# A change to a kernel

A Trainium2 kernel in raw Bass. Each change is traced through the code before it is run; then its result is given, and at the end why.

## The inputs

From the reference program:

~~~python
D_MODEL = 1024
BATCH = 1
SEQ = 1024
DEPTH = 1
DEC_BATCH = 8
DEC_SEQ = 16
PAST_LEN = 256
CHUNK = 64
MIX_W = D_MODEL // 2
HEAD_DIM = 64
LRU_BLOCKS = MIX_W // HEAD_DIM
LRU_BD = MIX_W // LRU_BLOCKS
LRU_CONV = 4
LRU_C = 8.0
SWA_HEADS = MIX_W // HEAD_DIM
SWA_KV = max(1, SWA_HEADS // 4)
WINDOW = 128
WINDOW_CHUNKS = WINDOW // CHUNK
RWKV_HEADS = MIX_W // HEAD_DIM
RWKV_HD = HEAD_DIM
W_LORA = 64
A_LORA = 64
G_LORA = 128
RWKV_COLS = 3 * MIX_W + W_LORA + A_LORA + G_LORA
RWKV_SPLITS = [MIX_W, 2 * MIX_W, 3 * MIX_W, 3 * MIX_W + W_LORA, 3 * MIX_W + W_LORA + A_LORA]
N_BRANCH = 3
SWA_COLS = (SWA_HEADS + 2 * SWA_KV) * HEAD_DIM
IN_COLS = 2 * MIX_W + SWA_COLS + RWKV_COLS + N_BRANCH * D_MODEL
IN_SPLITS = [MIX_W, 2 * MIX_W, 2 * MIX_W + SWA_COLS, 2 * MIX_W + SWA_COLS + RWKV_COLS]
N_MEM = 256
X_HEADS = 4
X_HD = D_MODEL // X_HEADS
D_FF = 11 * D_MODEL // 4
FFN_CONV = 3
RMS_EPS = 1e-6
GN_EPS = 64e-5
NEG = -1e30
~~~

The reference program's inputs, by name, type and shape:

~~~text
x_prompt: float32 [1, 1024, 1024]
x_sample: float32 [8, 16, 1024]
mem_prompt: float32 [1, 256, 1024]
state_lru_conv: float32 [1, 8, 3, 512]
state_lru_h: float32 [1, 8, 512]
cache_swa_k: float32 [1, 8, 128, 2, 64]
cache_swa_v: float32 [1, 8, 128, 2, 64]
state_rwkv_shift: float32 [1, 8, 1, 1792]
state_rwkv: float32 [1, 8, 8, 64, 64]
cache_mem_k: float32 [1, 8, 256, 4, 256]
cache_mem_v: float32 [1, 8, 256, 4, 256]
state_ffn_conv: float32 [1, 8, 2, 5632]
norm_mix: float32 [1, 1024]
w_in: float32 [1, 1024, 6656]
b_gate: float32 [1, 3, 1024]
lru_conv_w: float32 [1, 4, 512]
lru_conv_b: float32 [1, 512]
lru_gate_w: float32 [1, 2, 8, 64, 64]
lru_gate_b: float32 [1, 2, 512]
lru_lambda: float32 [1, 512]
swa_sink: float32 [1, 8]
rwkv_mu: float32 [1, 1792]
rwkv_w0: float32 [1, 512]
rwkv_w2: float32 [1, 64, 512]
rwkv_a0: float32 [1, 512]
rwkv_a2: float32 [1, 64, 512]
rwkv_g2: float32 [1, 128, 512]
rwkv_k_k: float32 [1, 512]
rwkv_k_a: float32 [1, 512]
rwkv_r_k: float32 [1, 8, 64]
rwkv_ln_w: float32 [1, 512]
rwkv_ln_b: float32 [1, 512]
w_branch: float32 [1, 3, 512, 1024]
w_out: float32 [1, 1024, 1024]
norm_x: float32 [1, 1024]
norm_mem: float32 [1, 1024]
w_xq: float32 [1, 1024, 1024]
w_mem_kv: float32 [1, 1024, 2048]
w_xo: float32 [1, 1024, 1024]
norm_ffn: float32 [1, 1024]
w_up: float32 [1, 1024, 5632]
ffn_conv_w: float32 [1, 3, 5632]
w_down: float32 [1, 2816, 1024]
norm_final: float32 [1024]
~~~

## The kernel

This version passes the check below. Parts that the changes do not touch are left out, as marked.

~~~python
from contextlib import ExitStack
import numpy as np
import concourse.bass as bass
from concourse import mybir
F32 = mybir.dt.float32
F32R = mybir.dt.float32r
ALU = mybir.AluOpType
ACT = mybir.ActivationFunctionType
AX = mybir.AxisListType
P = 128
D = 1024
KD = D // P
SEQ = 1024
NB, NS = 8, 16
T = SEQ + NB * NS
TC = 384
NTC = T // TC
TT = T // P
MIX = 512
KM = MIX // P
NH, HD = 8, 64
CH = 64
NCH = SEQ // CH
FF = 2816
KF = FF // P
NMEM = 256
XH, XHD = 4, 256
# ... lines 28 to 69 left out
    def sb(self, name, shape, dt=F32):
        return self.ctx.enter_context(self.nc.sbuf_tensor(f"{self.name}_{name}", shape, dt))
    def banks(self, n=8):
# ... lines 73 to 77 left out
class Product:
    def __init__(self, st, tag, kt, pairs, weights, xh, xl, banks, tc=TC, ntc=NTC, bufs=None):
        self.st, self.kt, self.pairs, self.w = st, kt, pairs, weights
        self.xh, self.xl, self.tc, self.ntc = xh, xl, tc, ntc
        self.bank = [banks[:ntc], banks[ntc:2 * ntc]]
        self.raw, self.hi, self.lo = bufs or Product.buffers(st, kt, tag)
# ... lines 84 to 89 left out
    def buffers(st, kt, tag):
        return tuple([st.sb(f"{tag}_{n}{s}", [P, kt, P], dt) for s in range(2)]
                     for n, dt in (("raw", F32), ("hi", F32R), ("lo", F32R)))
# ... lines 93 to 99 left out
    def split_hi(self, act, p, s):
# ... lines 101 to 103 left out
        act.copy(self.hi[s][:, 0:self.kt], self.raw[s][:, 0:self.kt]).then_inc(self.rounded, 1)
    def split_lo(self, dve, p, s):
        dve.wait_ge(self.rounded, p * 2 + (s + 1))
        dve.tensor_tensor(self.lo[s][:, 0:self.kt], self.raw[s][:, 0:self.kt],
# ... lines 108 to 124 left out
    def products(self, pe):
        def tile(p, s, wait):
# ... lines 127 to 129 left out
            passes = ((self.hi, self.xh), (self.lo, self.xh), (self.hi, self.xl))
# ... lines 131 to 143 left out
class Norm:
    def __init__(self, st, tag, xt, gain, xh, xl, ones, banks, tc=TC, ntc=NTC, kd=KD, bufs=None):
        self.xt, self.gain, self.xh, self.xl, self.ones, self.banks = xt, gain, xh, xl, ones, banks
# ... lines 147 to 155 left out
    def scalar(self, act):
# ... lines 157 to 163 left out
        for c in range(self.ntc):
            act.wait_ge(self.summed, self.kd * (c + 1))
            act.activation(self.rs[:, self.cols(c)], self.banks[c][:, 0:self.tc], ACT.Sqrt,
                           scale=1.0 / D, bias=self.eps[:, 0:1]).then_inc(self.rooted, 1)
        if self.xh is not None:
            for i in range(self.ntc * self.kd):
                c, k = divmod(i, self.kd)
                act.wait_ge(self.normed, i + 1)
                act.copy(self.xh[:, k, self.cols(c)], self.xn[:, i % 2, 0:self.tc]).then_inc(self.rounded, 1)
# ... lines 173 to 205 left out
def stage_in_projection(nc, env, io):
    with Stage(nc, "inproj") as st:
        banks = st.banks()
# ... lines 209 to 219 left out
        with nc.Block() as block:
# ... lines 221 to 232 left out
            def _(act):
# ... lines 234 to 237 left out
                def evac(p, s):
                    if not (isinstance(p, int) and p == 0):
                        act.wait_ge(stored[s], p * 16)
                    for c in range(NTC):
                        act.wait_ge(prod.ready, (p * 2 + s) * NTC + (c + 1))
                        act.copy(out[s][:, c * TC:(c + 1) * TC], prod.bank[s][c][:, 0:TC]).then_inc(prod.used, 1)
# ... lines 244 to 259 left out
def stage_lru(nc, env, io):
    with Stage(nc, "lru") as st:
        banks = st.banks()
# ... lines 263 to 269 left out
        S = st.sem
# ... lines 271 to 275 left out
        with nc.Block() as block:
# ... lines 277 to 304 left out
            def _(act):
# ... lines 306 to 308 left out
                act.activation(sp[:, 1], sp[:, 0], ACT.Exp, scale=-1.0).then_inc(S("e"), 1)
# ... lines 310 to 320 left out
                for ct in range(KM):
                    act.activation(a[:, ct], r[:, ct], ACT.Exp, scale=sp[:, 6, ct:ct + 1]).then_inc(S("a"), 1)
                    act.activation(m[:, ct], r[:, ct], ACT.Tanh, scale=sp[:, 5, ct:ct + 1]).then_inc(S("tanh"), 1)
# ... lines 324 to 391 left out
def stage_swa(nc, env, io):
    with Stage(nc, "swa") as st:
        banks = st.banks()
        q = st.sb("q", [P, 2, T // CH, 2, CH])
# ... lines 396 to 405 stand in the diff
        vc = st.sb("v_sample", [NK, NB, P])
        qm = st.sb("q_masked", [P, 4, NB, P])
        ss = st.sb("scores_sample", [P, NH, NK + 1])
        sst = st.sb("stat_sample", [P, 3, NH])
        pts = st.sb("probs_t_sample", [NK, NH, P])
        S = st.sem
        ident = env["mask"]("ident")
        SC = HD ** -0.5
        zt = io["z"]
        units = [(g, b) for g in range(2) for b in range(2)]
        with nc.Block() as block:
            @block.sync
            def _(eng):
                for ct in range(4):
                    eng.dma_start(q[:, ct // 2, :, ct % 2], zt[Z_Q + ct].rearrange("p (c t) -> p c t", t=CH)).then_inc(S("qkv_in"), 16)
# ... lines 421 to 431 left out
                eng.wait_ge(S("attended"), NCH)
                eng.wait_ge(S("sample_out"), 2)
                eng.dma_start(io["branch"][1], ob[:]).then_inc(S("stored"), 16)
                eng.wait_ge(S("stored"), 16 * 4)
            @block.gpsimd
            def _(pool):
                pool.memset(qm[:], 0.0).then_inc(S("q_zero"), 1)
                pool.wait_ge(S("q_zero"), 1)
                pool.wait_ge(S("qkv_in"), 16 * 9)
                for b in range(NB):
                    at = b * NS % CH
                    pool.tensor_copy(qm[:, :, b, b * NS:(b + 1) * NS].rearrange("p (g n) t -> p g n t", g=2),
                                     q[:, :, NCH + b * NS // CH, :, at:at + NS]).then_inc(S("q_masked"), 1)
                for n in range(2):
                    pool.tensor_copy(kc[:, n, :, 0:NS], k2[:, n, SEQ:T].rearrange("p (b s) -> p b s", b=NB)).then_inc(S("k_new"), 1)
# ... lines 447 to 454 stand in the diff
                    for g, b in units:
                        kk = k2[64 * b:64 * b + 64, 0 if b == g else 1, lo:lo + nk]
                        qq = q[64 * b:64 * b + 64, g, c].rearrange("p n t -> p (n t)")
                        mm = pe.matmul(bs[b][:, g * P:g * P + nk], qq, kk, start=True, stop=True, skip_group_check=True)
                    mm.then_inc(S("scores"), 1)
# ... lines 460 to 479 stand in the diff
                for h in range(NH):
                    g, b = h // 4, h % 2
                    for s in range(NB):
                        mm = pe.matmul(banks[6 + b][:, (h // 2) * NK:(h // 2 + 1) * NK], qm[64 * b:64 * b + 64, h // 2, s, :],
                                       kc[64 * b:64 * b + 64, 0 if b == g else 1, s, :], start=(s == 0), stop=(s == NB - 1),
                                       skip_group_check=True)
                mm.then_inc(S("scores_sample"), 1)
                pe.wait_ge(S("v_turned_copied"), NCH)
                for s in range(NB):
                    if s:
                        pe.wait_ge(S("v_sample_copied"), s)
                    pe.transpose(banks[2][0:NS, 0:P], v[:, SEQ + s * NS:SEQ + (s + 1) * NS], ident).then_inc(S("v_sample_turned"), 1)
                pe.wait_ge(S("probs_sample"), 1)
                for n in range(2):
                    pe.wait_ge(S("probs_t_sample") if n else S("probs_t"), n or NCH)
                    for h in range(4 * n, 4 * n + 4):
                        mm = pe.transpose(banks[3][0:NK, (h % 4) * P:(h % 4 + 1) * P], ss[:, h, 0:NK], ident)
# ... lines 497 to 499 left out
                pe.wait_ge(S("attended"), NCH)
                for g in range(2):
                    for b in range(2):
                        for s in range(NB):
                            mm = pe.matmul(banks[4 + g][64 * b:64 * b + 64, s * 2 * NS:(s + 1) * 2 * NS], vc[:, s, g * HD:(g + 1) * HD],
                                           pts[:, 4 * g + b:4 * g + b + 3:2, s * NS:(s + 1) * NS],
                                           start=True, stop=True, skip_group_check=True)
# ... lines 507 to 525 stand in the diff
                    act.copy(vc[0:NS, s, :], banks[2][0:NS, 0:P]).then_inc(S("v_sample_copied"), 1)
                act.wait_ge(S("centred_sample"), 1)
                act.activation(ss[:], ss[:], ACT.Exp).then_inc(S("exp_sample"), 1)
                for n in range(2):
                    act.wait_ge(S("probs_turned_sample"), n + 1)
                    act.copy(pts[:, 4 * n:4 * n + 4], banks[3][0:NK, :].rearrange("p (n t) -> p n t", n=4)).then_inc(S("probs_t_sample"), 1)
            @block.vector
            def _(dve):
# ... lines 534 to 536 left out
                    ins.then_inc(S("dve_step"), 1)
                    dve.wait_ge(S("dve_step"), steps[0])
                dve.wait_ge(S("qkv_in"), 16 * 9)
                for n, (g, b) in enumerate(units):
# ... lines 541 to 552 stand in the diff
                    dve.tensor_copy(x[:, :, P], sinkq[:]).then_inc(S("sink_put"), 1)
                    dve.wait_ge(S("scored"), 2 * c + 2)
                    dve.wait_ge(S("sink_put"), c + 1)
                    link(dve.tensor_reduce(z[:, 0], x[:, :, 0:nk], AX.X, ALU.max))
                    link(dve.tensor_tensor(z[:, 0], z[:, 0], sinkq[:], ALU.max))
                    m = z[:, 0].rearrange("p (n o) -> p n o", o=1)
# ... lines 559 to 578 stand in the diff
                link(dve.tensor_copy(ss[:, :, NK], sink[:]))
                link(dve.tensor_reduce(sst[:, 0], ss[:], AX.X, ALU.max))
                up = lambda x, n: x.rearrange("p (n o) -> p n o", o=1).broadcast_to([P, NH, n])
                dve.tensor_tensor(ss[:], ss[:], up(sst[:, 0], NK + 1), ALU.subtract).then_inc(S("centred_sample"), 1)
# ... lines 583 to 587 left out
                for g in range(2):
                    dve.tensor_copy(ob[:, 2 * g:2 * g + 2, SEQ:T].rearrange("p n (s t) -> p s n t", s=NB),
                                    banks[4 + g][:, 0:NB * 2 * NS].rearrange("p (s n t) -> p s n t", s=NB, n=2)).then_inc(S("sample_out"), 1)
def stage_rwkv(nc, env, io):
    with Stage(nc, "rwkv") as st:
        banks = st.banks()
# ... lines 594 to 612 left out
        MrbT, MrkT, TiT = ([two(f"{n}{i}", t4) for i in range(2)] for n in ("MrbT", "MrkT", "TT"))
# ... lines 614 to 620 left out
        S0bd, S0c = st.sb("state0_diag", [P, NB, KM, P]), st.sb("state0", [P, KM, NB, HD])
        X0T = Zm[0]
        Um = S0bd[:].rearrange("p b k v -> p b (k v)")
        S = st.sem
        mask, vec = env["mask"], env["vec"]
        ident, head = mask("ident"), mask("head")
# ... lines 627 to 633 left out
        heads = [(p, s, slice((2 * p + s) * HD, (2 * p + s + 1) * HD), slice(p * P, (p + 1) * P)) for p in range(KM) for s in range(2)]
        LAST = TT - 1
# ... lines 636 to 638 left out
        ROUNDS = range(-1, TT + 2)
        is_tile = lambda i: 0 <= i < TT
        def levels(t):
            return [n for n in (4, 8, 16, 32, 64) if n <= (CH if t < LAST else NS)] if is_tile(t) else []
        merges = [sum(len(levels(u)) for u in range(t)) for t in range(TT + 1)]
        written = lambda t: sum(4 * len(levels(u)) + 2 for u in range(t))
        with nc.Block() as block:
            @block.sync
            def _(eng):
                def load_z(u):
                    lo = u * P
                    first = 1 if u in (0, LAST) else 0
                    eng.dma_start(z[u % 2][:, :, first:P + 1], zt[Z_RW:Z_G, :, lo - 1 + first:lo + P].rearrange("n p t -> p n t")).then_inc(S(f"z_in{u % 2}"), 16)
# ... lines 652 to 677 left out
                eng.wait_ge(S("state"), NCH)
# ... lines 679 to 682 left out
                for slot in range(2):
                    eng.wait_ge(S(f"out_stored{slot}"), 16 * ((TT + 1 - slot) // 2))
            @block.gpsimd
            def _(pool):
# ... lines 687 to 732 left out
                for r in range(-1, TT + 3):
# ... lines 734 to 760 left out
                    if u < LAST:
                        pool.wait_ge(S("P"), 3 * u + 2)
                        pool.tensor_copy(pend[u % 3][:], Pp[:, :, CH - 1:P:CH]).then_inc(S("pend"), 1)
# ... lines 764 to 772 left out
            def _(act):
                def lora_inputs(u):
# ... lines 775 to 779 left out
                    act.copy(wl[64:128, :], zs(u)[64:128, 12, :]).then_inc(S("lora_in"), 1)
                def copy_u(b, c):
                    act.wait_ge(S("U"), 2 * b + c + 1)
                    act.copy(U[rows(c), :], banks[0][rows(c), :]).then_inc(S("U_copied"), 1)
                def copy_z(t, i):
                    for s in range(2):
                        act.wait_ge(S("Z"), 2 * (merges[t] + i) + s + 1)
                        act.copy(flat(Zm[s][:]), banks[2 + s][:]).then_inc(S("Z_copied"), 1)
                def copy_l(t, s):
                    act.wait_ge(S("grams"), 4 * t + 2 * s + 2)
                    act.copy(flat(L[s][:]), banks[2][:]).then_inc(S("L"), 1)
                def copy_tokens(u, n, dst):
# ... lines 792 to 794 left out
                    act.copy(dst[u % 3][:], banks[PREP][:]).then_inc(S("tok_copied"), 1)
                def sides(src, dst, ready, u):
# ... lines 797 to 799 left out
                    for s in range(2):
                        act.copy(dst[s][rows(s)], src[rows(s)]).then_inc(S("sides"), 1)
                def deviation2(n):
                    act.wait_ge(S("centred"), n + 1)
                    act.activation(dev2[:], OT[n % 2][:], ACT.Square).then_inc(S("dev2"), 1)
                def deviation(n):
                    act.wait_ge(S("var"), n + 1)
                    act.activation(flat(dev[:]), banks[1 if n < LAST else 2][:], ACT.Sqrt, scale=1.0 / HD,
                                   bias=env["eps"][:, 1:2]).then_inc(S("dev"), 1)
                act.wait_ge(S("zeros"), 6)
                for r in ROUNDS:
# ... lines 811 to 825 left out
                    if b == LAST:
                        act.wait_ge(S("X0T"), 1)
                        act.copy(flat(X0T[:]), banks[3][:]).then_inc(S("X0T_copied"), 1)
                        act.wait_ge(S("U"), NCH + 1)
                        act.copy(U[:], banks[6][:]).then_inc(S("U_copied"), 1)
# ... lines 831 to 841 left out
                    if prep:
# ... lines 843 to 845 left out
                        act.copy(GO[u % 4][:], bank4(PREP)).then_inc(S("g"), 1)
# ... lines 847 to 851 left out
                        act.activation(Pi[:], c_[:], ACT.Exp, scale=DEC).then_inc(S("P"), 1)
                        act.activation(Pp[:], c_[:], ACT.Exp, scale=-DEC).then_inc(S("P"), 1)
                        act.activation(Pv[:], cprev[:], ACT.Exp, scale=-DEC).then_inc(S("P"), 1)
# ... lines 855 to 870 left out
                    if is_tile(b):
# ... lines 872 to 874 left out
                        act.copy(OT[b % 2][:], bank4(7)).then_inc(S("o"), 1)
                    if norm:
                        act.wait_ge(S("normed"), n + 1)
                        for ct in range(KM):
                            o = OT[n % 2][:, ct]
                            act.activation(o, o, ACT.Identity, scale=vb1("rwkv_ln_w", ct), bias=vb1("rwkv_ln_b", ct)).then_inc(S("affine"), 1)
            @block.vector
            def _(dve):
# ... lines 883 to 906 left out
                def masked(t, s):
# ... lines 908 to 918 left out
                    tt(TiT[q][s][:], TiT[q][s][:], mb("ident"), ALU.add).then_inc(S("T"), 1)
                    dve.wait_ge(S("L"), 2 * t + s + 1)
                    link(tt(Ti[s][:], L[s][:], mb("off2"), ALU.mult))
                    tt(Ti[s][:], Ti[s][:], mb("ident"), ALU.add).then_inc(S("T"), 1)
# ... lines 923 to 926 left out
                for r in ROUNDS:
# ... lines 928 to 937 left out
                    if norm:
                        o = OT[n % 2]
                        dve.wait_ge(S("mean"), n + 1)
                        stt(out=flat(o[:]), in0=banks[0 if n < LAST else 3][:], scalar=-1.0 / HD, in1=flat(o[:]),
                            op0=ALU.mult, op1=ALU.add).then_inc(S("centred"), 1)
# ... lines 943 to 950 left out
                    if b == LAST:
                        dve.wait_ge(S("X"), NCH + 1)
                        tt(X[:], banks[4][:], Z1[b % 2][:], ALU.add).then_inc(S("X_added"), 1)
                        dve.wait_ge(S("U_copied"), NCH + 1)
                        for part, src in enumerate((U, Vt[b % 3])):
                            if part:
                                dve.wait_ge(S("S_update"), NCH + 1)
                            for s in range(NB):
                                dve.tensor_scalar(Um[:, s, :], src[:], env["sample_rows"][:, s:s + 1], None, ALU.mult).then_inc(S("row_masked"), 1)
                        dve.wait_ge(S("S_update"), NCH + 2)
# ... lines 961 to 1026 left out
            def _(pe):
# ... lines 1028 to 1043 left out
                def from_state(b, c):
# ... lines 1045 to 1051 left out
                    if b and c == 0:
                        pe.wait_ge(S("centred"), b)
# ... lines 1054 to 1113 left out
                def samples():
# ... lines 1115 to 1117 left out
                    pe.wait_ge(S("Z1_copied"), TT)
                    pe.wait_ge(S("T"), written(TT))
                    for p in range(KM):
                        for i in range(NB):
                            bc = slice(i * NS, (i + 1) * NS)
                            pc = slice(p * P + i * NS, p * P + (i + 1) * NS)
                            first = p == 0 and i == 0
# ... lines 1125 to 1128 left out
                    for p in range(KM):
                        mm = pe.transpose(banks[4][:, p * P:(p + 1) * P], X0T[:, p, :], ident)
                    mm.then_inc(S("X"), 1)
                    pe.wait_ge(S("X_added"), NCH + 1)
# ... lines 1133 to 1135 left out
                    pe.wait_ge(S("U_copied"), NCH + 1)
                    outputs(LAST)
                    pe.wait_ge(S("centred"), LAST)
# ... lines 1139 to 1235 left out
class StreamSplit:
# ... lines 1237 to 1246 left out
    def scalar(self, act):
        for k in range(self.n):
            act.wait_ge(self.arrived[k % self.SLOTS], 16 * (k // self.SLOTS + 1))
            act.copy(self.xh[:, k], self.ring[:, k % self.SLOTS]).then_inc(self.rounded, 1)
# ... lines 1251 to 1261 left out
def stage_merge(nc, env, io):
    with Stage(nc, "merge") as st:
        banks = st.banks()
        S = st.sem
# ... lines 1266 to 1275 left out
        with nc.Block() as block:
# ... lines 1277 to 1317 left out
            def _(dve):
                for n in range(3):
                    splits[n].vector(dve)
                    prod = prods[n]
                    def evac(p, s):
# ... lines 1323 to 1325 left out
                        elif n == 2:
# ... lines 1327 to 1352 left out
        banks = st.banks()
        S = st.sem
# ... lines 1355 to 1396 left out
def stage_queries(nc, env, io):
    with Stage(nc, "xq") as st:
        banks = st.banks()
        S = st.sem
        xt, vec = env["xt"], env["vec"]
        xh, xl = st.sb("xh", [P, KD, T], F32R), st.sb("xl", [P, KD, T], F32R)
        mem = st.sb("mem", [P, KD, NMEM])
# ... lines 1404 to 1407 left out
        nm = Norm(st, "nm", mem, vec[:, VAT["norm_mem"]:], xh, xl, ones, banks, tc=NMEM, ntc=1, bufs=nbufs)
        nx.eps = nm.eps = env["eps"]
        pq = Product(st, "wq", KD, KD // 2, wtile(io["w_xq"], KD), xh, xl, banks, bufs=bufs)
        pm = Product(st, "wm", KD, KD, wtile(io["w_mem_kv"], KD), xh, xl, banks[6:8], tc=NMEM, ntc=1, bufs=bufs)
        kv = env["kv"]
        with nc.Block() as block:
# ... lines 1414 to 1420 left out
            def _(act):
# ... lines 1422 to 1426 left out
                def evac(p, s):
                    if not (isinstance(p, int) and p == 0):
                        act.wait_ge(S(f"q_stored{s}"), p * 16)
                    for c in range(NTC):
                        act.wait_ge(pq.ready, (p * 2 + s) * NTC + (c + 1))
                        act.copy(out[s][:, c * TC:(c + 1) * TC], pq.bank[s][c][:, 0:TC]).then_inc(pq.used, 1)
# ... lines 1433 to 1440 left out
            def _(dve):
                nm.vector(dve)
                def evac(p, s):
                    dve.wait_ge(pm.ready, p * 2 + (s + 1))
                    dve.tensor_copy(kv[:, bass.ds(p * 2 + s, 1)].rearrange("p o t -> p (o t)"), pm.bank[s][0][:, 0:NMEM]).then_inc(pm.used, 1)
# ... lines 1446 to 1457 left out
def stage_cross(nc, env, io):
    with Stage(nc, "cross") as st:
        banks = st.banks()
        S = st.sem
        kv, ident = env["kv"], env["mask"]("ident")
        q = st.sb("q", [P, KD, T])
        v = st.sb("v", [P, 2, D])
        s_ = [st.sb(f"scores{i}", [P, XH, NMEM]) for i in range(2)]
        stat = [st.sb(f"stat{i}", [P, 3, XH]) for i in range(2)]
        pt = st.sb("probs_t", [P, XH, 2, P])
        o = [st.sb(f"out{i}", [P, KD, P]) for i in range(2)]
        qm = st.sb("q_masked", [P, KD, 2, P])
        ks = [st.sb(f"k_sample{i}", [P, KD, NMEM]) for i in range(2)]
        vs = [st.sb(f"v_sample{i}", [P, 2, D]) for i in range(2)]
        SC = XHD ** -0.5
        NT = TT - 1
        b2 = lambda i: banks[i][:].rearrange("p (h m) -> p h m", h=2)
        dt_ = lambda i: banks[i][:].rearrange("p (n t) -> p n t", n=4)
        with nc.Block() as block:
            @block.sync
            def _(sp):
                sp.dma_start(q[:], io["q"]).then_inc(S("q_in"), 16)
                for b in range(NB):
                    if b >= 2:
                        sp.wait_ge(S("k_used"), b - 1)
                    sp.dma_start(ks[b % 2][:], io["mem_k"][b]).then_inc(S(f"k_in{b % 2}"), 16)
# ... lines 1484 to 1488 left out
            def _(pool):
                pool.wait_ge(S("q_in"), 16)
                for b in range(NB):
                    if b >= 2:
                        pool.wait_ge(S("k_used"), b - 1)
                    pool.memset(qm[:, :, b % 2], 0.0).then_inc(S("q_zero"), 1)
                    pool.wait_ge(S("q_zero"), b + 1)
                    pool.tensor_copy(qm[:, :, b % 2, b * NS:(b + 1) * NS], q[:, :, SEQ + b * NS:SEQ + (b + 1) * NS]).then_inc(S("q_masked"), 1)
            def softmax_scores(pe, t, keys):
                if t:
                    pe.wait_ge(S("scored"), 2 * t)
                for h in range(XH):
                    for d in range(2):
                        mm = pe.matmul(banks[h // 2][:, (h % 2) * NMEM:(h % 2 + 1) * NMEM], q[:, 2 * h + d, t * P:(t + 1) * P],
                                       keys(h, d), start=(d == 0), stop=(d == 1), skip_group_check=True)
                mm.then_inc(S("scores"), 1)
            def turn_probs(pe, t):
                pe.wait_ge(S("probs"), t + 1)
                if t:
                    pe.wait_ge(S("probs_t"), 2 * t)
                for h in range(XH):
                    for m in range(2):
                        mm = pe.transpose(banks[2 + h // 2][:, ((h % 2) * 2 + m) * P:((h % 2) * 2 + m + 1) * P],
                                          s_[t % 2][:, h, m * P:(m + 1) * P], ident)
                mm.then_inc(S("probs_turned"), 1)
                pe.wait_ge(S("probs_t"), 2 * (t + 1))
                if t:
                    pe.wait_ge(S("out_copied"), 2 * t)
            @block.tensor
            def _(pe):
                for n in range(4):
                    if n >= 2:
                        pe.wait_ge(S("v_copied"), n - 1)
                    for j in range(4):
                        m, f = n // 2, (n % 2) * 4 + j
                        mm = pe.transpose(banks[6 + n % 2][:, j * P:(j + 1) * P], kv[:, KD + f, m * P:(m + 1) * P], ident)
                    mm.then_inc(S("v_turned"), 1)
                pe.wait_ge(S("v_copied"), 4)
                pe.wait_ge(S("q_in"), 16)
                for t in range(NT + 1):
                    if t < NT:
                        softmax_scores(pe, t, lambda h, d: kv[:, 2 * h + d, :])
                    if t == 0:
                        continue
                    turn_probs(pe, t - 1)
                    for f in range(KD):
                        for m in range(2):
                            mm = pe.matmul(banks[4 + f // 4][:, (f % 4) * P:(f % 4 + 1) * P], v[:, m, f * P:(f + 1) * P],
                                           pt[:, f // 2, m, :], start=(m == 0), stop=(m == 1), skip_group_check=True)
                    mm.then_inc(S("weighted"), 1)
                pe.wait_ge(S("scored"), 2 * NT)
                for b in range(NB):
                    pe.wait_ge(S("q_masked"), b + 1)
                    pe.wait_ge(S(f"k_in{b % 2}"), 16 * (b // 2 + 1))
                    for h in range(XH):
                        for d in range(2):
                            first = b == 0 and d == 0
                            mm = pe.matmul(banks[h // 2][:, (h % 2) * NMEM:(h % 2 + 1) * NMEM], qm[:, 2 * h + d, b % 2, :],
                                           ks[b % 2][:, 2 * h + d, :], start=(first and h % 2 == 0), stop=(b == NB - 1 and d == 1),
                                           skip_group_check=True)
                    mm.then_inc(S("k_used"), 1)
                mm_scores = pe.matmul(banks[7][:, 0:2], ident, ident[:, 0:2], start=True, stop=True)
                mm_scores.then_inc(S("scores"), 1)
                turn_probs(pe, NT)
                for b in range(NB):
                    pe.wait_ge(S(f"v_in{b % 2}"), 16 * (b // 2 + 1))
                    for f in range(KD):
                        for m in range(2):
                            mm = pe.matmul(banks[4 + f // 4][:, (f % 4) * P + b * NS:(f % 4) * P + (b + 1) * NS],
                                           vs[b % 2][:, m, f * P:(f + 1) * P], pt[:, f // 2, m, b * NS:(b + 1) * NS],
                                           start=(m == 0), stop=(m == 1), skip_group_check=True)
                    mm.then_inc(S("v_used"), 1)
                pe.matmul(banks[7][:, 0:2], ident, ident[:, 0:2], start=True, stop=True).then_inc(S("weighted"), 1)
            @block.scalar
            def _(act):
                for n in range(4):
# ... lines 1565 to 1573 stand in the diff
                    act.wait_ge(S("weighted"), t + 1)
                    if t >= 2:
                        act.wait_ge(S(f"out_stored{t % 2}"), 16 * (t // 2))
                    for n in range(2):
                        act.copy(o[t % 2][:, 4 * n:4 * n + 4], dt_(4 + n)).then_inc(S("out_copied"), 1)
                    act.wait_ge(S("out_copied"), 2 * t + 2)
                    act.dma_start(io["xo"][:, :, t * P:(t + 1) * P], o[t % 2][:]).then_inc(S(f"out_stored{t % 2}"), 16)
                act.wait_ge(S("out_stored0"), 16 * 5)
                act.wait_ge(S("out_stored1"), 16 * 4)
            @block.vector
            def _(dve):
                steps = [0]
                def link(ins):
                    steps[0] += 1
# ... lines 1588 to 1594 stand in the diff
                        dve.wait_ge(S("probs_turned"), t - 1)
                    for n in range(2):
                        dve.tensor_reduce(z[:, 0, 2 * n:2 * n + 2], b2(n), AX.X, ALU.max).then_inc(S("maxed"), 1)
                    dve.wait_ge(S("maxed"), 2 * t + 2)
                    for n in range(2):
                        m = z[:, 0, 2 * n:2 * n + 2].rearrange("p (h o) -> p h o", o=1).broadcast_to([P, 2, NMEM])
# ... lines 1601 to 1610 stand in the diff
        S = st.sem
        xt, vec = env["xt"], env["vec"]
        xh, xl = st.sb("xh", [P, KD, T], F32R), st.sb("xl", [P, KD, T], F32R)
        PAD = 2 + SEQ + NB * (2 + NS)
# ... lines 1615 to 1626 left out
        with nc.Block() as block:
# ... lines 1628 to 1662 left out
            def _(act):
                norm.scalar(act)
                def evac(p, s):
# ... lines 1666 to 1668 left out
                    for c in range(NTC):
                        act.wait_ge(prod.ready, (p * 2 + s) * NTC + (c + 1))
                        n = TC if c < NTC - 1 else SEQ - c * TC
                        f = act.copy(u[s][:, 2 + c * TC:2 + c * TC + n], prod.bank[s][c][:, 0:n]).then_inc(S(f"u{s}"), 1)
                    act.copy(padded(u[s])[:, :, 2:], prod.bank[s][NTC - 1][:, TC - NB * NS:TC].rearrange("p (b s) -> p b s", b=NB)).then_inc(S(f"u{s}"), 1)
# ... lines 1674 to 1716 left out
        banks = st.banks()
        S = st.sem
# ... lines 1719 to 1738 left out
OUTS = {"y": [P, KD, T], "o_conv_p": [KM, P, 3], "o_conv_s": [KM, P, NB, 3], "o_h": [P, KM, NB + 1],
        "o_swa_new": [2, P, P + NB * NS], "o_swa_kept": [2 * NB, (P - NS) * P], "o_shift": [P, NRW, NB + 1], "o_state_p": [P, KM, P], "o_state_s": [P, KM, NB, HD],
        "o_mem": [P, 2 * KD, NMEM], "o_ffn": [P, 2 * KF, 2 * (NB + 1)]}
SCRATCH = {"z": [Z_N, P, T], "branch": [3, P, KM, T], "merged": [P, KD, T], "q": [P, KD, T], "xo": [P, KD, T], "h": [P, KF, T]}
def hybrid_stream_step(nc, io, stages=99):
    for name, shape in SCRATCH.items():
        io[name] = nc.dram_tensor(f"scratch_{name}", shape, F32, kind="Internal").ap() if name not in io else io[name]
    with ExitStack() as ctx:
        sb = lambda n, s: ctx.enter_context(nc.sbuf_tensor(n, s, F32))
# ... lines 1748 to 1760 left out
        with nc.sbuf_tensor("mem_kv", [P, 2 * KD, NMEM], F32) as kv:
# ... lines 1762 to 1768 left out
def lay_out(i):
# ... lines 1770 to 1773 left out
    a = {"xt": feat(np.concatenate([i["x_prompt"].reshape(SEQ, D), i["x_sample"].reshape(NB * NS, D)])),
         "memt": feat(i["mem_prompt"].reshape(NMEM, D)), "masks": shape_masks()}
# ... lines 1776 to 1788 left out
    k = one["cache_swa_k"][:, CH:]
    two = [k.transpose(2, 3, 0, 1).reshape(P, NB, CH), k[:, :, ::-1].transpose(2, 3, 0, 1).reshape(P, NB, CH)]
    a["swa_k"] = c(np.stack(two, axis=1))
    a["swa_v"] = c(one["cache_swa_v"][:, CH:].transpose(1, 0, 2, 3).reshape(CH, NB, P))
# ... lines 1793 to 1797 left out
    s0 = one["state_rwkv"].reshape(NB, KM, 2, HD, HD).transpose(2, 4, 1, 0, 3)
    a["s0"] = c(s0.reshape(P, KM, NB, HD))
    diag = np.zeros((2, HD, NB, KM, 2, HD), np.float32)
# ... lines 1801 to 1803 left out
    a["mem_k"] = c(one["cache_mem_k"].reshape(NB, NMEM, KD, P).transpose(0, 3, 2, 1))
# ... lines 1805 to 1807 left out
def hand_back(o):
# ... lines 1809 to 1813 left out
    new = o["o_swa_new"].transpose(0, 2, 1).reshape(2, P + NB * NS, 2, HD)
    swa_p = [c(n[:P].reshape(1, 1, P, 2, HD)) for n in new]
    kept = o["o_swa_kept"].reshape(2, 1, NB, P - NS, 2, HD)
    swa_s = [np.concatenate([old, n[P:].reshape(1, NB, NS, 2, HD)], axis=2) for old, n in zip(kept, new)]
    shift = o["o_shift"].transpose(2, 1, 0).reshape(NB + 1, 1, NRW * P)
    sp = o["o_state_p"].reshape(2, HD, KM, 2, HD)
    s_p = np.stack([sp[s, :, :, s] for s in range(2)]).transpose(2, 0, 3, 1).reshape(1, 1, NH, HD, HD)
    s_s = o["o_state_s"].reshape(2, HD, KM, NB, HD).transpose(3, 2, 0, 4, 1).reshape(1, NB, NH, HD, HD)
    ffn = o["o_ffn"].transpose(2, 1, 0).reshape(NB + 1, 2, 2 * FF)
    mem = o["o_mem"].transpose(2, 1, 0).reshape(NMEM, 2, XH, XHD)
# ... lines 1824 to 1837 left out
~~~

## The check

Each version is built for the chip and then run in the instruction-level simulator with its race detector on. The run must end, and the outputs must be finite and agree with the reference within bounds. A version can fail by a data race, a semaphore race, a deadlock, NaN or inf, wrong values, a read of memory that it has not written, or a refusal by the build. The simulator fills memory that was never written with NaN and refuses most reads of bytes that still belong to an earlier tile.

## Change 1, to the kernel above

~~~diff
--- before.py
+++ after.py
@@ -396,10 +396,10 @@
         k2 = st.sb("k", [P, 2, T])
         v = st.sb("v", [P, T])
         sink, sinkq = st.sb("sink", [P, NH]), st.sb("sink_of_row", [P, 4])
-        s_ = [st.sb(f"scores{i}", [P, 4, P + 1]) for i in range(2)]
+        s_ = [st.sb(f"scores{i}", [P, 4, P + 1]) for i in range(3)]
         stat = [st.sb(f"stat{i}", [P, 3, 4]) for i in range(2)]
         pt = [st.sb(f"probs_t{i}", [P, 4, P]) for i in range(2)]
-        vt = [st.sb(f"v_t{i}", [P, P]) for i in range(2)]
+        vt = [st.sb(f"v_t{i}", [P, P]) for i in range(3)]
         ob = st.sb("out", [P, 4, T])
         NK = NS + CH
         kc = st.sb("k_sample", [P, 2, NB, NK])
@@ -447,8 +447,10 @@
             @block.tensor
             def _(pe):
                 pe.wait_ge(S("qkv_in"), 16 * 9)
-                for c in range(NCH):
-                    lo, nk = max(c - 1, 0) * CH, CH * min(c + 1, 2)
+                def keys_of(c):
+                    return max(c - 1, 0) * CH, CH * min(c + 1, 2)
+                def scores(c):
+                    lo, nk = keys_of(c)
                     bs = banks[0:2]
                     if c:
                         pe.wait_ge(S("scored"), 2 * c)
@@ -460,20 +462,30 @@
                     if c >= 1:
                         pe.wait_ge(S("v_turned_copied"), c)
                     pe.transpose(banks[2][0:nk, 0:P], v[:, lo:lo + nk], ident).then_inc(S("v_turned"), 1)
+                def turn_probs(c):
+                    nk = keys_of(c)[1]
                     pe.wait_ge(S("probs"), c + 1)
                     if c:
                         pe.wait_ge(S("probs_t"), c)
                     for n in range(4):
-                        mm = pe.transpose(banks[3][0:nk, n * P:(n + 1) * P], s_[c % 2][:, n, 0:nk], ident)
+                        mm = pe.transpose(banks[3][0:nk, n * P:(n + 1) * P], s_[c % 3][:, n, 0:nk], ident)
                     mm.then_inc(S("probs_turned"), 1)
+                def weigh(c):
+                    nk = keys_of(c)[1]
                     pe.wait_ge(S("probs_t"), c + 1)
                     pe.wait_ge(S("v_turned_copied"), c + 1)
                     if c:
                         pe.wait_ge(S("attended"), c)
                     for n, (g, b) in enumerate(units):
-                        mm = pe.matmul(banks[4 + g][64 * b:64 * b + 64, 0:P], vt[c % 2][0:nk, g * HD:(g + 1) * HD],
+                        mm = pe.matmul(banks[4 + g][64 * b:64 * b + 64, 0:P], vt[c % 3][0:nk, g * HD:(g + 1) * HD],
                                        pt[c % 2][0:nk, n, :], start=True, stop=True, skip_group_check=True)
                     mm.then_inc(S("weighted"), 1)
+                for i in range(NCH + 2):
+                    if i < NCH:
+                        scores(i)
+                    if i >= 2:
+                        turn_probs(i - 2)
+                        weigh(i - 2)
                 pe.wait_ge(S("q_masked"), NB)
                 pe.wait_ge(S("k_new"), 2)
                 pe.wait_ge(S("cache_in"), 32)
@@ -507,19 +519,27 @@
                 mm.then_inc(S("weighted_sample"), 1)
             @block.scalar
             def _(act):
-                for c in range(NCH):
-                    nk = CH * min(c + 1, 2)
-                    act.wait_ge(S("centred"), c + 1)
-                    n = nk if c == 0 else P + 1
-                    act.activation(s_[c % 2][:, :, 0:n], s_[c % 2][:, :, 0:n], ACT.Exp).then_inc(S("exp"), 1)
-                    if c == 0:
-                        act.activation(s_[0][:, :, P:P + 1], s_[0][:, :, P:P + 1], ACT.Exp).then_inc(S("exp_sink0"), 1)
-                    act.wait_ge(S("v_turned"), c + 1)
-                    if c >= 2:
-                        act.wait_ge(S("weighted"), c - 1)
-                    act.copy(vt[c % 2][0:nk, :], banks[2][0:nk, 0:P]).then_inc(S("v_turned_copied"), 1)
-                    act.wait_ge(S("probs_turned"), c + 1)
-                    act.copy(pt[c % 2][0:nk], banks[3][0:nk, :].rearrange("p (n t) -> p n t", n=4)).then_inc(S("probs_t"), 1)
+                for i in range(NCH + 2):
+                    if i < NCH:
+                        nk = CH * min(i + 1, 2)
+                        act.wait_ge(S("v_turned"), i + 1)
+                        if i >= 3:
+                            act.wait_ge(S("weighted"), i - 2)
+                        act.copy(vt[i % 3][0:nk, :], banks[2][0:nk, 0:P]).then_inc(S("v_turned_copied"), 1)
+                    if i >= 2:
+                        c = i - 2
+                        nk = CH * min(c + 1, 2)
+                        act.wait_ge(S("probs_turned"), c + 1)
+                        if c >= 2:
+                            act.wait_ge(S("weighted"), c - 1)
+                        act.copy(pt[c % 2][0:nk], banks[3][0:nk, :].rearrange("p (n t) -> p n t", n=4)).then_inc(S("probs_t"), 1)
+                    if i < NCH:
+                        nk = CH * min(i + 1, 2)
+                        act.wait_ge(S("centred"), i + 1)
+                        n = nk if i == 0 else P + 1
+                        act.activation(s_[i % 3][:, :, 0:n], s_[i % 3][:, :, 0:n], ACT.Exp).then_inc(S("exp"), 1)
+                        if i == 0:
+                            act.activation(s_[0][:, :, P:P + 1], s_[0][:, :, P:P + 1], ACT.Exp).then_inc(S("exp_sink0"), 1)
                 act.wait_ge(S("cache_in"), 32)
                 for s in range(NB):
                     act.wait_ge(S("v_sample_turned"), s + 1)
@@ -541,12 +561,12 @@
                     for half in range(2):
                         h = 4 * g + 2 * half + b
                         link(dve.tensor_copy(sinkq[64 * half:64 * half + 64, n:n + 1], sink[64 * half:64 * half + 64, h:h + 1]))
-                for c in range(NCH):
+                def centre(c):
                     nk = CH * min(c + 1, 2)
-                    x, z = s_[c % 2], stat[c % 2]
+                    x, z = s_[c % 3], stat[c % 2]
                     dve.wait_ge(S("scores"), c + 1)
-                    if c >= 2:
-                        dve.wait_ge(S("probs_turned"), c - 1)
+                    if c >= 3:
+                        dve.wait_ge(S("probs_turned"), c - 2)
                     for b in range(2):
                         dve.tensor_scalar(x[:, b::2, 0:nk], banks[b][:, 0:2 * P].rearrange("p (g k) -> p g k", g=2)[:, :, 0:nk],
                                           SC, None, ALU.mult).then_inc(S("scored"), 1)
@@ -559,20 +579,31 @@
                     if c == 0:
                         link(dve.tensor_tensor(x[:, :, P:P + 1], x[:, :, P:P + 1], m, ALU.subtract))
                         dve.tensor_tensor(x[:, :, 0:nk], x[:, :, 0:nk], m.broadcast_to([P, 4, nk]), ALU.subtract).then_inc(S("centred"), 1)
-                        dve.wait_ge(S("exp_sink0"), 1)
                     else:
                         dve.tensor_tensor(x[:], x[:], m.broadcast_to([P, 4, P + 1]), ALU.subtract).then_inc(S("centred"), 1)
+                def normalise(c):
+                    nk = CH * min(c + 1, 2)
+                    x, z = s_[c % 3], stat[c % 2]
+                    if c == 0:
+                        dve.wait_ge(S("exp_sink0"), 1)
                     dve.wait_ge(S("exp"), c + 1)
                     link(dve.tensor_reduce(z[:, 1], x[:, :, 0:nk], AX.X, ALU.add))
                     link(dve.tensor_tensor(z[:, 1], z[:, 1], x[:, :, P], ALU.add))
                     link(dve.reciprocal(z[:, 2], z[:, 1]))
                     dve.tensor_tensor(x[:, :, 0:nk], x[:, :, 0:nk], z[:, 2].rearrange("p (n o) -> p n o", o=1).broadcast_to([P, 4, nk]),
                                       ALU.mult).then_inc(S("probs"), 1)
-                    dve.wait_ge(S("weighted"), c + 1)
-                    for g in range(2):
-                        o = dve.tensor_copy(ob[:, 2 * g:2 * g + 2, c * CH:(c + 1) * CH],
-                                            banks[4 + g][:, 0:P].rearrange("p (n t) -> p n t", n=2))
-                    o.then_inc(S("attended"), 1)
+                for i in range(NCH + 3):
+                    if i < NCH:
+                        centre(i)
+                    if 1 <= i <= NCH:
+                        normalise(i - 1)
+                    if i >= 3:
+                        c = i - 3
+                        dve.wait_ge(S("weighted"), c + 1)
+                        for g in range(2):
+                            o = dve.tensor_copy(ob[:, 2 * g:2 * g + 2, c * CH:(c + 1) * CH],
+                                                banks[4 + g][:, 0:P].rearrange("p (n t) -> p n t", n=2))
+                        o.then_inc(S("attended"), 1)
                 dve.wait_ge(S("scores_sample"), 1)
                 for b in range(2):
                     link(dve.tensor_scalar(ss[:, b::2, 0:NK], banks[6 + b][:, 0:4 * NK].rearrange("p (n k) -> p n k", n=4), SC, None, ALU.mult))
@@ -1565,9 +1596,13 @@
                     m, f = n // 2, (n % 2) * 512
                     act.wait_ge(S("v_turned"), n + 1)
                     act.copy(v[:, m, f:f + 512], banks[6 + n % 2][:]).then_inc(S("v_copied"), 1)
-                for t in range(TT):
-                    act.wait_ge(S("centred"), t + 1)
-                    act.activation(s_[t % 2][:], s_[t % 2][:], ACT.Exp, scale=SC).then_inc(S("exp"), 1)
+                for i in range(TT + 1):
+                    if i < TT:
+                        act.wait_ge(S("centred"), i + 1)
+                        act.activation(s_[i % 2][:], s_[i % 2][:], ACT.Exp, scale=SC).then_inc(S("exp"), 1)
+                    if i == 0:
+                        continue
+                    t = i - 1
                     act.wait_ge(S("probs_turned"), t + 1)
                     for n in range(2):
                         act.copy(pt[:, 2 * n:2 * n + 2].rearrange("p h m t -> p (h m t)"), banks[2 + n][:]).then_inc(S("probs_t"), 1)
@@ -1588,7 +1623,7 @@
                     ins.then_inc(S("dve_step"), 1)
                     dve.wait_ge(S("dve_step"), steps[0])
                 up = lambda x: x.rearrange("p (h o) -> p h o", o=1).broadcast_to([P, XH, NMEM])
-                for t in range(TT):
+                def centre(t):
                     x, z = s_[t % 2], stat[t % 2]
                     dve.wait_ge(S("scores"), t + 1)
                     if t >= 2:
@@ -1601,10 +1636,17 @@
                         dve.tensor_tensor(x[:, 2 * n:2 * n + 2], b2(n), m, ALU.subtract).then_inc(S("scored"), 1)
                     dve.wait_ge(S("scored"), 2 * t + 2)
                     dve.tensor_copy(z[:, 1], z[:, 0]).then_inc(S("centred"), 1)
+                def normalise(t):
+                    x, z = s_[t % 2], stat[t % 2]
                     dve.wait_ge(S("exp"), t + 1)
                     link(dve.tensor_reduce(z[:, 1], x[:], AX.X, ALU.add))
                     link(dve.reciprocal(z[:, 2], z[:, 1]))
                     dve.tensor_tensor(x[:], x[:], up(z[:, 2]), ALU.mult).then_inc(S("probs"), 1)
+                for t in range(TT + 1):
+                    if t < TT:
+                        centre(t)
+                    if t:
+                        normalise(t - 1)
 def stage_up(nc, env, io):
     with Stage(nc, "up") as st:
         banks = st.banks()
~~~

### Trace

1. The diff, hunk by hunk.
   - Hunk 1 (swa): `s_` and `vt` grow from 2 to 3 slots; `stat` and `pt` keep 2.
   - Hunks 2 and 3 (swa tensor): the chunk loop becomes `scores(i)` for i < 16, then `turn_probs(i-2)` and `weigh(i-2)`; banks 0 to 5; semaphores scored, v_turned, probs, probs_t, attended, weighted.
   - Hunk 4 (swa scalar): the order per trip is now the vt copy of i, the pt copy of i-2, the exp of i.
   - Hunks 5 and 6 (swa vector): `centre(i)`, `normalise(i-1)`, then the output copy of i-3; the s_ slot wait becomes `c >= 3`, `c - 2`.
   - Hunk 7 (cross scalar): exp of i, then the probs_t and output copies of i-1, for i in 0..9.
   - Hunks 8 and 9 (cross vector): `centre(t)`, then `normalise(t-1)`, for t in 0..9.

2. Space. One `s_` slot is 4·129·4 = 2064 bytes per partition and one `vt` slot is 512. Growth is 2576 bytes, and it is small against the printed tiles of the stage.

3. Does a third `s_` slot get overwritten while still in use? `centre(3)` writes slot 0 after `dve.wait_ge(S("probs_turned"), c - 2)`, which is 1, so `turn_probs(0)` has finished reading it. `turn_probs(0)` itself waited for probs 1, so exp and normalise of chunk 0 are also over. At c = 15 the wait is 13, meaning chunk 12, slot 0. Every consumer uses `% 3`. Chunk 0 fills only 64 keys and reads only 64, plus column P; chunk 3 rewrites all 129 columns. Closed.

4. Does `vt[i % 3]` get overwritten under a matmul? At i = 3 the scalar engine waits for weighted 1, so `weigh(0)` is done; at i = 15 it waits for 13, so `weigh(12)` is done. Bank 2 is rewritten by the tensor engine only after `v_turned_copied >= c`. `pt[c % 2]` waits for weighted c-1, so `weigh(c-2)` is done. Bank 3 waits for probs_t c. All are closed by those waits.

5. `stat` still has 2 slots while two chunks are in flight on it. Does `normalise(2)` overwrite `z[:, 2]` while the last multiply of `normalise(0)` reads it? That multiply is not linked, and the Trainium skill's VectorE page warns that program order alone is no visibility fence. The chain is: multiply → probs 1 → `turn_probs(0)` → probs_turned 1 → the pt copy of 0 → the exp of 2 on the same scalar queue → `dve.wait_ge(S("exp"), 3)`. Ordered. For `z[:, 0]`, `centre(2)` follows `normalise(0)`, which waited for exp 1 and hence for the subtraction of chunk 0. Closed.

6. Can swa block? First trips: the tensor engine issues scores 0, 1, 2, needing scored 2 and 4 from `centre(0)` and `centre(1)`. The scalar engine copies vt 0, does exp 0, copies vt 1, does exp 1, copies vt 2, then waits for probs_turned 1. `normalise(0)` needs only exp 1, so `turn_probs(0)` runs and pt is copied. Trip 3: `scores(3)` needs scored 6; `centre(3)` needs scores 4 and probs_turned 1; `weigh(1)` needs attended 1, which comes in vector trip 3 after `centre(3)` and `normalise(2)`, whose exp 3 is issued in scalar trip 2. No cycle. Tail: the tensor engine ends with chunk 15 at i = 17, the scalar engine with chunk 15 at i = 17, the vector engine copies chunk 15 at i = 18. Attended reaches 16. Trips i ≥ 16 call no `centre` and wait for no missing scores. Closed.

7. PSUM in swa: banks 0 and 1 are rewritten only after scored 2c; banks 4 and 5 only after attended c, and read after weighted c+1. Sample work uses banks 2 and 3 after v_turned_copied 16 and probs_t 16. No unordered pair on a bank.

8. Cross, first trips. Tensor: `softmax_scores(0)`; then at t = 1 scores 1, `turn_probs(0)`, weights 0. Vector: `centre(0)`, `centre(1)`, `normalise(0)`. `centre(1)` needs scores 2, issued before `turn_probs(0)`; `normalise(0)` then gives probs 1. Scalar: exp 0, exp 1, the pt copies of 0. This runs.

9. Cross, middle trip t = 4. Tensor: scores 4 needs scored 8 from `centre(3)`, then `turn_probs(3)` waits for probs 4. Vector trip 4: `centre(4)` needs scores 5 and probs_turned 3, both available, then `normalise(3)` gives probs 4. The scalar engine's exp 4 comes before its pt copies of 3. It runs because scores t precede `turn_probs(t-1)` on the tensor queue.

10. Cross, last trips. Here NT = TT - 1 = 8, and tile 8 is the sample tile. Is scores 9 still issued before `turn_probs(7)`? In the tensor loop, `if t < NT:` skips scoring at t = 8, so only 8 increments of scores have been issued. The next call is `turn_probs(pe, 7)`, which starts with `pe.wait_ge(S("probs"), t + 1)`, that is 8. The ninth increment is `mm_scores.then_inc(S("scores"), 1)`, placed after the whole loop.

11. The other side of that wait: vector trip t = 8 runs `centre(8)` first, because 8 < TT = 9. It starts with `dve.wait_ge(S("scores"), t + 1)`, that is 9. Only after it comes `normalise(7)`, whose multiply makes probs 8. So far probs is 7, from `normalise(6)` in trip 7. The tensor engine waits for probs 8, the vector engine for scores 9, and each holds the instruction that the other needs.

12. Can another engine raise either one? The printed increments of probs are only in `normalise`, and those of scores only on the tensor queue of this stage. The scalar engine at i = 8 waits for centred 9, also behind `centre(8)`. The old order, `normalise(7)` before the wait for scores 9, broke this cycle; the new order closes it.

13. Before that point in cross, does anything race? `s_[t % 2]` is rewritten after probs_turned t-1, and `z[:, 2]` is ordered through the same wait. The scalar copies keep their waits. Nothing fails earlier there.

14. Weighing: swa traces clean, and its slot waits match three slots. In cross the cycle at tile 8 depends on no timing and is met on every schedule. The forecast is a hang, with the tensor engine at probs 8 and the vector engine at scores 9.

Verdict before the run: it deadlocks (chance of passing: 2 in 100).

### Result

The version deadlocked.

~~~text
DeadlockException: Deadlock detected!
simulate(): machine quiescent with 20 timeline(s) still parked — deadlock:
  core 0 I-10649: parked on SemWait { wait: SyncWait { sync_type: semaphore, id: 103, ant_name: Some("cross_k_used"), wait_mode: sem_ge_imm, wait_value: Some(1), wait_reg: None }, receive_overhead_ns: 0 }
  core 0 I-10684: parked on SemWait { wait: SyncWait { sync_type: semaphore, id: 103, ant_name: Some("cross_k_used"), wait_mode: sem_ge_imm, wait_value: Some(1), wait_reg: None }, receive_overhead_ns: 35 }
  core 0 I-10995: parked on SemWait { wait: SyncWait { sync_type: semaphore, id: 113, ant_name: Some("cross_probs"), wait_mode: sem_ge_imm, wait_value: Some(8), wait_reg: None }, receive_overhead_ns: 12 }
  core 0 I-11341: parked on SemWait { wait: SyncWait { sync_type: semaphore, id: 118, ant_name: Some("cross_centred"), wait_mode: sem_ge_imm, wait_value: Some(9), wait_reg: None }, receive_overhead_ns: 8 }
[cut]
~~~

## Trying a fix

Steps 10 to 12 found this: I-10995 on `cross_probs` 8 is `turn_probs(pe, 7)`, and I-11341 on `cross_centred` 9 is the scalar exp of tile 8. Vector and scalar must finish tile 7 first: its `probs_t` 16 also gates the tensor queue. Both `cross_k_used` parks merely follow.

~~~diff
--- before.py
+++ after.py
@@ -1598,5 +1598,5 @@
                     act.copy(v[:, m, f:f + 512], banks[6 + n % 2][:]).then_inc(S("v_copied"), 1)
                 for i in range(TT + 1):
-                    if i < TT:
+                    if i < NT:
                         act.wait_ge(S("centred"), i + 1)
                         act.activation(s_[i % 2][:], s_[i % 2][:], ACT.Exp, scale=SC).then_inc(S("exp"), 1)
@@ -1604,4 +1604,7 @@
                         continue
                     t = i - 1
+                    if t == NT:
+                        act.wait_ge(S("centred"), t + 1)
+                        act.activation(s_[t % 2][:], s_[t % 2][:], ACT.Exp, scale=SC).then_inc(S("exp"), 1)
                     act.wait_ge(S("probs_turned"), t + 1)
                     for n in range(2):
@@ -1644,7 +1647,9 @@
                     dve.tensor_tensor(x[:], x[:], up(z[:, 2]), ALU.mult).then_inc(S("probs"), 1)
                 for t in range(TT + 1):
+                    if t == NT:
+                        normalise(t - 1)
                     if t < TT:
                         centre(t)
-                    if t:
+                    if t and t != NT:
                         normalise(t - 1)
 def stage_up(nc, env, io):
~~~

`normalise(7)` now gives probs 8 before `centre(8)` waits for scores 9, and the scalar engine gives probs_t 16 and out_copied 16 before it waits for centred 9. The tensor queue then reaches the sample scores. Each tile still gets one exp and one normalise, and tiles 0 to 7 stay staggered. The main risk is that `normalise(7)` no longer follows the probs_turned 7 wait, though it works on the other slot. Later stages are unchanged. Chance of passing: 90 in 100.

The patched version passed the check.

The pass confirms that no wait cycle is left in the patched version, and that swa and the cross tail run clean; it was not run on a chip. The patch cures the fault but gives up the stagger between tiles 7 and 8. "Vector and scalar must finish tile 7 first" is too strong: the sample scores could instead move ahead of `turn_probs(pe, 7)`, keeping that overlap. No hunk was tested alone.

## Why change 1 failed

The rule is in the code: each engine's stream halts at an unmet `wait_ge`, so a cycle of waits never ends. Before the change, each vector trip ran the normalising of its tile before the next tile's wait for scores, so the sample scores could stand after the tensor loop.

A chip would hang too: the cycle is in the waits themselves, and the Trainium skill's page on debugging hangs names unsatisfiable semaphore waits as a cause.

The trace in hindsight. The forecast of a hang was right. Steps 10 and 11 decided it, with step 12 excluding another source.

Step 6 is false where it says "`normalise(0)` needs only exp 1": for c = 0 it also waits `dve.wait_ge(S("exp_sink0"), 1)`. The scalar engine issues that increment in trip 0, so no cycle comes of it.

The first run halted in the cross stage, past swa, which agrees with steps 3 to 7. It could not test the cross tail; the patched version ran through it, with tile 7 finished before tile 8 on the vector and scalar engines.

To carry over. When a consumer loop is reordered to start item t + 1 before finishing item t, check the last trip: if the last item's producer stands outside the producer loop, see whether it still waits on the item that the consumer has postponed.
